# A change to a kernel

A Trainium2 kernel in raw Bass. Each change is traced through the code before it is run; then its result is given, and at the end why.

## The inputs

From the reference program:

~~~python
D_MODEL = 1024
BATCH = 1
SEQ = 256
DEPTH = 2
MIX = D_MODEL
A_WIDTH = MIX // 2
M_WIDTH = MIX - A_WIDTH
A_HEADS = 4
A_DH = A_WIDTH // (2 * A_HEADS)
A_DV = 2 * A_DH
M_HEADS = 4
M_DH = M_WIDTH // M_HEADS
CONV_K = 4
CHUNK = 64
Q_BLOCK = 128
N_BUCKETS = 32
MAX_DIST = 128
D_FF = (7 * D_MODEL) // 2
N_EXPERTS = 8
TOP_K = 2
EPS = 1e-6
IN_SIZES = (A_WIDTH, A_WIDTH, A_WIDTH, M_WIDTH, M_WIDTH, M_WIDTH, M_WIDTH, M_HEADS, M_HEADS)
IN_W = sum(IN_SIZES)
IN_SPLITS = tuple(int(s) for s in np.cumsum(IN_SIZES)[:-1])
kernel_name = "hymba_diffattn_mlstm_moe_trunk"
F32 = jnp.float32
_drawn_inputs = setup_inputs
def setup_inputs(seed: int = 0) -> dict:
    key = jax.random.key(seed)
    ks = jax.random.split(key, 24)
    n_dense = (DEPTH + 1) // 2
    n_moe = DEPTH // 2
    D = D_MODEL
    nrm = jax.random.normal
    gate_b = jnp.stack([
        0.1 * nrm(ks[8], (DEPTH, M_HEADS), F32),
        jnp.linspace(3.0, 6.0, M_HEADS, dtype=F32)[None, :] + 0.1 * nrm(ks[9], (DEPTH, M_HEADS), F32),
    ], axis=1)
    return {
        "x": nrm(ks[0], (BATCH, SEQ, D), F32),
        "c": nrm(ks[1], (BATCH, D), F32),
        "rel_bias": 0.5 * nrm(ks[2], (N_BUCKETS, A_HEADS), F32),
        "ada_w": 0.5 * D ** -0.5 * nrm(ks[3], (DEPTH, D, 6 * D), F32),
        "ada_b": 0.02 * nrm(ks[4], (DEPTH, 6 * D), F32),
        "norm_g": 1.0 + 0.05 * nrm(ks[5], (DEPTH, 4, D), F32),
        "w_in": D ** -0.5 * nrm(ks[6], (DEPTH, D, IN_W), F32),
        "gate_b": gate_b,
        "conv_w": CONV_K ** -0.5 * nrm(ks[10], (DEPTH, CONV_K, 2 * M_WIDTH), F32),
        "conv_b": 0.02 * nrm(ks[11], (DEPTH, 2 * M_WIDTH), F32),
        "lam_vec": 0.1 * nrm(ks[12], (DEPTH, 4, A_DH), F32),
        "attn_norm_g": 1.0 + 0.05 * nrm(ks[13], (DEPTH, A_DV), F32),
        "mlstm_norm_g": 1.0 + 0.05 * nrm(ks[14], (DEPTH, M_WIDTH), F32),
        "w_out": MIX ** -0.5 * nrm(ks[15], (DEPTH, MIX, D), F32),
        "ffn_w1": D ** -0.5 * nrm(ks[16], (n_dense, D, D_FF), F32),
        "ffn_w3": D ** -0.5 * nrm(ks[17], (n_dense, D, D_FF), F32),
        "ffn_w2": D_FF ** -0.5 * nrm(ks[18], (n_dense, D_FF, D), F32),
        "router_w": D ** -0.5 * nrm(ks[19], (n_moe, D, N_EXPERTS), F32),
        "moe_w1": D ** -0.5 * nrm(ks[20], (n_moe, N_EXPERTS, D, D_FF), F32),
        "moe_w3": D ** -0.5 * nrm(ks[21], (n_moe, N_EXPERTS, D, D_FF), F32),
        "moe_w2": D_FF ** -0.5 * nrm(ks[22], (n_moe, N_EXPERTS, D_FF, D), F32),
    }
def setup_inputs(seed=0):
    import zlib
    import numpy as np
    out = dict(_drawn_inputs(seed))
    spreads = {}
    factors = {'conv_b': 5.485}
    for name, (base, spread) in spreads.items():
        noise = np.random.default_rng([zlib.crc32(name.encode()), seed]).standard_normal(out[name].shape)
        drawn = base * np.exp(spread * noise) if base else spread * noise
        out[name] = jnp.asarray(drawn.astype(out[name].dtype))
    for name, factor in factors.items():
        out[name] = (out[name] * factor).astype(out[name].dtype)
    return out
~~~

## The kernel

This version passes the check below. Parts that the changes do not touch are left out, as marked.

~~~python
import math
from contextlib import ExitStack
import numpy as np
import concourse.bass as bass
from concourse import mybir
F32 = mybir.dt.float32
F32R = mybir.dt.float32r
I32 = mybir.dt.int32
U32 = mybir.dt.uint32
ACT = mybir.ActivationFunctionType
ALU = mybir.AluOpType
AX = mybir.AxisListType.X
P = 128
S = 256
NT = S // P
D = 1024
KT = D // P
L = 2
H = 4
DH = 64
DFF = 3584
NE = 8
NC = 512
NCH = DFF // NC
N_BUCKETS, MAX_DIST = 32, 128
EPS = 1e-6
NEG = -1e30
RAW = 14
MOE_RAW = 21
SPLIT = 4
QW = 1024
GROUPS = [("gate", 0), ("up", 0)]
# ... lines 33 to 40 left out
W_IN = [("mq", 1536), ("mk", 2048), ("mv", 2560), ("mo", 3072), ("aq", 0), ("ak", 512), ("av", 1024)]
# ... lines 42 to 69 stand in the diff
    k[:, 0:128] = np.eye(P)
# ... lines 71 to 89 left out
def trunk(nc, x, c, rel_bias, ada_w, ada_b, norm_g, w_in, gate_b, conv_w, conv_b, lam_vec, attn_norm_g,
          mlstm_norm_g, w_out, ffn_w1, ffn_w3, ffn_w2, router_w, moe_w1, moe_w3, moe_w2, tables, out):
    with ExitStack() as ctx:
        def sb(name, shape, dt=F32):
            return ctx.enter_context(nc.sbuf_tensor(name, shape, dt))
        sems = {}
        def sem(name):
            if name not in sems:
                sems[name] = ctx.enter_context(nc.semaphore(name))
            return sems[name]
        raw = sb("raw", [P, RAW, QW])
        w_hi = sb("w_hi", [P, SPLIT, QW], F32R)
        w_lo = sb("w_lo", [P, SPLIT, QW], F32R)
        hT_hi = sb("hT_hi", [P, KT, S], F32R)
        hT_lo = sb("hT_lo", [P, KT, S], F32R)
# ... lines 105 to 108 left out
        K = sb("K", [P, 1536])
        grow = sb("grow", [P, 3, D])
        biasT = sb("biasT", [P, H, S])
        colT = sb("colT", [P, 3, P])
        cact = sb("cact", [P, KT])
        cT = sb("cT", [P, KT])
        modcol = sb("modcol", [P, 48])
# ... lines 116 to 118 left out
        gw_hi = sb("gw_hi", [P, KT, 8], F32R)
        gw_lo = sb("gw_lo", [P, KT, 8], F32R)
        gbias = sb("gbias", [H, 4])
        lamc = sb("lamc", [P, 8])
        eps = sb("eps", [P, 1])
        small = sb("small", [P, 64])
        att = sb("att", [P, H, 8])
        area = sb("area", [P, 13568])
        ident, negm, before, iota, ones = (K[:, i * P:(i + 1) * P] for i in range(5))
        onehot = K[0:N_BUCKETS + 1, 640:1024]
        headsel = K[0:H, 1024:1536]
        def part(at, *shape):
            n = int(np.prod(shape))
            v = area[:, at:at + n]
            if len(shape) == 2:
                v = v.rearrange("p (a b) -> p a b", a=shape[0])
            if len(shape) == 3:
                v = v.rearrange("p (a b c) -> p a b c", a=shape[0], b=shape[1])
            return v
        qk = part(0, 2 * H, S)
# ... lines 139 to 145 left out
        aT = part(10496, 2, 384)
# ... lines 147 to 154 stand in the diff
        ytmp1 = part(8192, D)
        ngb = part(9216, 4, D)
# ... lines 157 to 170 stand in the diff
        ranks = routing[:, 0:18].rearrange("p (a b) -> p a b", a=NT)
        sel = routing[:, 18:36].rearrange("p (a b) -> p a b", a=NT)
        gates = routing[:, 36:54].rearrange("p (a b) -> p a b", a=NT)
        lg = routing[:, 54:70].rearrange("p (a b) -> p a b", a=NT)
        top = routing[:, 70:86].rearrange("p (a b) -> p a b", a=NT)
# ... lines 176 to 182 stand in the diff
        PS = ctx.enter_context(nc.psum_tensor("PS", [P, 8, 512], F32))
        scratch = nc.dram_tensor("bias_rows_dram", [H, P, 384], F32)
        def source(p, q):
            kind, l, n = p
            if kind == "ada":
                return ada_w[l].rearrange("(k p) n -> p k n", p=P)[:, 2 * q:2 * q + 2, n * NC:(n + 1) * NC]
            if kind == "in":
                at = W_IN[n][1]
                return w_in[l].rearrange("(k p) n -> p k n", p=P)[:, 2 * q:2 * q + 2, at:at + NC]
            if kind == "out":
                return w_out[l].rearrange("(k p) n -> p k n", p=P)[:, 2 * q:2 * q + 2, n * NC:(n + 1) * NC]
            return hidden_source(ffn_w1[0], ffn_w3[0], ffn_w2[0], n, q)
# ... lines 195 to 200 left out
        def raw_slot(i, wide):
            v = raw[:, i % RAW, :]
            return v if wide else v.rearrange("p (k n) -> p k n", k=2)
# ... lines 204 to 207 left out
        class Pass:
# ... lines 209 to 211 left out
            def _v(self, base, per):
                base += per * NE * self.round
# ... lines 214 to 229 stand in the diff
                return self._v(n, 1)
# ... lines 231 to 237 left out
        def gw_load(eng, n):
            w = w_in[n].rearrange("(k p) n -> p k n", p=P)[:, :, GATE_COL:GATE_COL + 8] if n < L else \
                router_w[0].rearrange("(k p) n -> p k n", p=P)
            eng.dma_start(gw[:], w).then_inc(sem("gw_loaded"), 16)
# ... lines 242 to 254 stand in the diff
                dst = moe_slot(q) if what == "down" else moe_slot(q).rearrange("p (k n) -> p k n", k=2)
                sync.wait_ge(sem("raw_used"), free)
# ... lines 257 to 265 left out
                            sync.wait_ge(sem("hT_lo_done"), TURNS)
# ... lines 267 to 284 left out
                sync.dma_start(out[0, i * P:(i + 1) * P, :], xs[:, i, :]).then_inc(sem("out_stored"), 16)
# ... lines 286 to 314 stand in the diff
                               ).then_inc(sem(f"pool_loaded{i % 2}"), 16)
            rows = len(POOL_ADA) * KT
# ... lines 317 to 322 stand in the diff
            for h in range(H):
                skew = bass.AP(scratch, h * P * 384 + P - 1, [[383, P], [1, S]])
# ... lines 325 to 335 stand in the diff
                    nc.gpsimd.tensor_scalar(row, row, cact[:, k:k + 1], None, ALU.mult).then_inc(sem("pool_scaled"), 1)
                    pool.wait_ge(sem("pool_scaled"), i + 1)
                    nc.gpsimd.tensor_tensor(acc, acc, row, ALU.add).then_inc(sem("pool_added"), 1)
                    pool.wait_ge(sem("pool_added"), i - m)
# ... lines 340 to 350 left out
        def _(act):
# ... lines 352 to 357 stand in the diff
            def after(ins):
                done[0] += 1
                ins.then_inc(sem("act_step"), 1)
                act.wait_ge(sem("act_step"), done[0])
            def hi_quarter(src, w, w_free):
                if w_free is not None:
# ... lines 364 to 371 stand in the diff
                nc.scalar.activation(dst, src, ACT.Sqrt, bias=eps[:, 0:1], scale=scale).then_inc(sem("root_done"), 1)
# ... lines 373 to 387 left out
                    act.wait_ge(sem("turned"), t)
                    if t > 2:
                        act.wait_ge(sem("hT_lo_done"), t - 2)
# ... lines 391 to 403 left out
            nc.scalar.activation(colT[:, 2, 0:10], PS[:, 4, 2 * P:2 * P + 10], ACT.Copy).then_inc(sem("cols_ready"), 1)
            act.wait_ge(sem("bias_rows"), 1)
            nc.scalar.activation(brows, PS[:, 0:4, 0:384], ACT.Copy).then_inc(sem("bias_rows_copied"), 1)
            act.wait_ge(sem("lam_sums"), 1)
            nc.scalar.activation(lamc[:, 0:4], small[:, 8:12], ACT.Exp).then_inc(sem("lam_exp"), 1)
# ... lines 409 to 418 stand in the diff
# ... lines 419 to 425 left out
            def silu_conv(l, half):
                act.wait_ge(sem("conv_done"), 2 * l + half + 1)
                v = qk[:, 4 * half:4 * half + 4, :]
                nc.scalar.activation(v, v, ACT.Silu).then_inc(sem("qk_ready"), 1)
# ... lines 430 to 443 left out
# ... lines 444 to 452 stand in the diff
# ... lines 453 to 488 left out
# ... lines 489 to 495 stand in the diff
                split_turned(lambda k: modA[:, 1, k:k + 1], lambda k: modcol[:, 24 + k:25 + k],
                             ("late_cols_taken", 1) if l else ("ada_taken", 10))
            def extras(ps, q):
                for ch in range(NCH):
                    if q == LAST_Q[("gate", ch)] + SPLIT:
                        act.wait_ge(sem("w_used"), ps.split(LAST_Q[("gate", ch)]))
# ... lines 502 to 515 left out
            act.wait_ge(sem("w_used"), dense.split(PASS_Q - 1))
# ... lines 517 to 549 left out
                            act.wait_ge(sem("w_used"), ps.split(LAST_Q[("up", NCH - 1)]))
# ... lines 551 to 553 left out
                    act.wait_ge(sem("w_used"), ps.split(PASS_Q - 1))
# ... lines 555 to 563 left out
        def _(dve):
            done = [0]
            def after(ins):
                done[0] += 1
                ins.then_inc(sem("dve_step"), 1)
                dve.wait_ge(sem("dve_step"), done[0])
            def lo_quarter(src, w, hi):
                dve.wait_ge(sem("hi_ready"), hi)
# ... lines 572 to 578 stand in the diff
                dve.wait_ge(sem("root_done"), roots[0])
                after(nc.vector.reciprocal(dst, src))
            def normalise():
                for i in range(NT):
                    invert_root(small[:, 4 + i:5 + i], small[:, 2 + i:3 + i])
                    nc.vector.tensor_scalar(xn[:, i, :], xs[:, i, :], small[:, 4 + i:5 + i], None,
                                            ALU.mult).then_inc(sem("xn_ready"), 1)
            turns = [0]
            def split_turned():
                for b in range(4):
                    turns[0] += 1
# ... lines 590 to 614 stand in the diff
                after(nc.vector.tensor_tensor(grow[:, g, half], PS[:, bank, :], grow[:, g, half], ALU.add))
                return nc.vector.tensor_tensor(grow[:, g, half], grow[:, g, half], ngb[:, gain, half], ALU.mult)
            def mod_columns(l, n, count, bank):
                c = slice(4 * n, 4 * (n + count))
                after(nc.vector.tensor_tensor(modcol[:, c], PS[:, bank, c],
                                              colT[:, 1, 48 * l + c.start:48 * l + c.stop], ALU.add))
            def mod_scale(l, sub):
                at, s = 8 * (4 * l + 2 * sub), 8 * (1 + 3 * sub)
# ... lines 623 to 660 stand in the diff
                    dve.wait_ge(sem("gates_done"), n)
                after(nc.vector.tensor_copy(gw_hi[:], gw[:]))
# ... lines 663 to 669 stand in the diff
# ... lines 670 to 742 left out
            def mixer(l):
# ... lines 744 to 761 stand in the diff
# ... lines 762 to 781 left out
                for i in range(NT):
                    nc.vector.tensor_tensor(heads(xn[:, i, 0:NC]), heads(xn[:, i, 0:NC]),
                                            wide(small[:, 24 + 4 * i:28 + 4 * i]), ALU.mult)
                    nc.vector.tensor_tensor(heads(xn[:, i, NC:D]), heads(xn[:, i, NC:D]),
                                            wide(mroot[:, 4 * i:4 * i + 4]), ALU.mult).then_inc(sem("mixed_ready"), 1)
                split_turned()
# ... lines 788 to 798 stand in the diff
                    if q == LAST_Q[("up", ch)] + SPLIT:
                        dve.wait_ge(sem("w_used"), ps.split(LAST_Q[("up", ch)]))
# ... lines 801 to 804 left out
                    if q == turn_after(ch) + SPLIT:
                        dve.wait_ge(sem("sT_hi_done"), ps.chunk(ch))
                        for b in range(ps.blocks):
                            ins = nc.vector.tensor_tensor(sT_lo[:, :, b * P:(b + 1) * P],
# ... lines 809 to 828 stand in the diff
                    ada_take(n - 1)
# ... lines 830 to 839 left out
            nxt = 0
            for g in range(len(GROUPS)):
                for q in range(4):
# ... lines 843 to 849 stand in the diff
# ... lines 850 to 861 left out
# ... lines 862 to 869 stand in the diff
# ... lines 870 to 875 left out
            nc.vector.tensor_tensor(sel[:, :, 0:NE], pick[:, 0], pick[:, 1], ALU.add).then_inc(sem("sel_ready"), 1)
# ... lines 877 to 936 left out
        def _(pe):
            def three(dst, a_hi, a_lo, b_hi, b_lo, start, stop):
                nc.tensor.matmul(dst, a_hi, b_hi, start=start, stop=False, skip_group_check=True)
                nc.tensor.matmul(dst, a_hi, b_lo, start=False, stop=False, skip_group_check=True)
                return nc.tensor.matmul(dst, a_lo, b_hi, start=False, stop=stop, skip_group_check=True)
# ... lines 942 to 947 left out
            def turn(src_sem, counts):
# ... lines 949 to 951 left out
                    pe.wait_ge(sem("hT_lo_done"), turned[0])
                if turned[0] == 8:
                    pe.wait_ge(sem("ada_taken"), 10)
                if turned[0] == 12:
                    pe.wait_ge(sem("late_rows_taken"), 3)
                for b in range(4):
                    for j in range(2):
                        for i in range(NT):
                            k = 2 * b + j
                            ins = nc.tensor.transpose(PS[:, b, j * S + i * P:j * S + (i + 1) * P],
# ... lines 962 to 983 stand in the diff
                return ins
# ... lines 985 to 996 stand in the diff
# ... lines 997 to 1016 left out
                    pe.wait_ge(sem("conv_done"), 2 * l + m + 1)
                else:
                    pe.wait_ge(sem("in_out"), 5 * l + m - 1)
            def mlstm_logits(l, h):
# ... lines 1021 to 1023 left out
# ... lines 1024 to 1030 stand in the diff
                hs = headsel[:, h * P:(h + 1) * P]
# ... lines 1032 to 1034 left out
                mm(PS[:, 4, S:384], ident, negm, False, True).then_inc(sem("decay_logits"), 1)
                mm(PS[:, 5, 0:S], qk[:, H + h, 0:P], qk[:, h, :])
                mm(PS[:, 5, S:384], qk[:, H + h, P:S], qk[:, h, P:S]).then_inc(sem("mqk_done"), 1)
            def mlstm_sums(l, h):
# ... lines 1039 to 1043 left out
                for i in range(NT):
                    for dst, rhs in ((PS[:, 6 + i, h * P:(h + 1) * P], vh),
# ... lines 1046 to 1048 left out
                        else:
                            mm(dst, Sw[:, P:S], rhs(0), True, False)
# ... lines 1051 to 1058 stand in the diff
                    for q in range(4):
                        for h in range(H):
                            if 4 * (n - 4) + q == DECAY_AT[h]:
# ... lines 1062 to 1083 stand in the diff
                            mm(PS[:, 7, 8 * i:8 * i + 4], grows[:, 4, i * P:(i + 1) * P], ident[0:H, 0:H])
# ... lines 1085 to 1087 left out
                for h in range(H + 1):
# ... lines 1089 to 1101 left out
                    if h >= 1:
# ... lines 1103 to 1116 left out
                        for cc in range(2):
                            o = PS[:, 4 + g, 2 * cc * P:2 * (cc + 1) * P]
                            mm(o[:, 0:P], aT[:, cc, 0:P], vh(0))
                            mm(o[:, P:S], aT[:, cc, P:S], vh(0), True, False)
# ... lines 1121 to 1142 stand in the diff
                    pe.wait_ge(sem("sT_lo_done"), ps.chunk(ch))
# ... lines 1144 to 1157 left out
                ins.then_inc(sem("w_used"), 1)
# ... lines 1159 to 1167 left out
            pe.wait_ge(sem("rows_loaded"), 16 * 6)
# ... lines 1169 to 1171 left out
            pe.wait_ge(sem("relb_ready"), 1)
# ... lines 1173 to 1178 left out
            for n in range(4):
                ada_reduce(n)
# ... lines 1181 to 1187 stand in the diff
                ins = columns(acc1[:, LATE_ADA.index((1, n)), :], n, 0)
            ins.then_inc(sem("late_cols_summed"), 1)
            late_rows(2, ((1, 4, 3),))
            pe.wait_ge(sem("x_added"), 4)
# ... lines 1192 to 1198 stand in the diff
            mm(PS[:, 6, 24:32], before, sel[:, 1, 0:NE], False, True)
            mm(PS[:, 6, 32:40], ones, sel[:, 0, 0:NE], True, False)
            mm(PS[:, 6, 32:40], ones, sel[:, 1, 0:NE], False, True).then_inc(sem("ranks_done"), 1)
# ... lines 1202 to 1260 left out
~~~

## The check

Each version is built for the chip and then run in the instruction-level simulator with its race detector on. The run must end, and the outputs must be finite and agree with the reference within bounds. A version can fail by a data race, a semaphore race, a deadlock, NaN or inf, wrong values, a read of memory that it has not written, or a refusal by the build. The simulator fills memory that was never written with NaN and refuses most reads of bytes that still belong to an earlier tile. The race detector takes semaphore waits and drains, with what follows from them, as order. Queue order serves between TensorE's matmuls and transposes, except in the row-tile case below; on another engine it does not order a compute instruction's write after an earlier compute instruction's read, whatever the distance. It also counts as data races, when nothing orders them, two engines on one PSUM bank and 32-partition quadrant, reads included; two matmuls from different row tiles of one tiling mode into one bank and quadrant; and two Pool instructions in which different Q7 cores both read or both write the same 16 partitions, the cores being counted from each operand's start partition. A wait on an engine's compute instruction covers its earlier compute instructions. Most reads of SBUF or PSUM bytes last written under another tensor's name are refused, padding included.

## Change 1, to the kernel above

~~~diff
--- before.py
+++ after.py
@@ -42,28 +42,40 @@
 GATE_COL = 3584
 FEATURE_MAJOR = ("mq", "mk", "aq", "ak")
 DECAY_AT = (1, 3, 5, 7)
-PLAN = [("ada", 0, n) for n in range(4)]
-PLAN += [("in", 0, i) for i in range(len(W_IN))] + [("out", 0, 0), ("out", 0, 1)]
+ADA_BESIDE = {0: 4, 1: 5, 5: 6}
+POOL_ADA = (7, 8, 9)
+ADA_ORDER = [0, 1, 2, 3, 4, 5, 7, 8, 9, 6]
 LATE_ADA = [(0, 10), (0, 11)] + [(1, n) for n in range(12)]
-_a = 0
-for _i in range(len(GROUPS)):
-    PLAN += [("ffn", 0, _i)]
-    if _i % 3 != 2:
-        PLAN += [("ada", *LATE_ADA[_a])]
-        _a += 1
-assert _a == len(LATE_ADA)
-POOL_ADA = (4, 5, 6, 7, 8, 9)
 TURNS = 4 * 6
-PLAN += [("in", 1, i) for i in range(len(W_IN))] + [("out", 1, 0), ("out", 1, 1)]
+def plan():
+    late = iter(LATE_ADA)
+    for n in range(4):
+        for q in range(4):
+            yield ("ada", 0, n), q
+    for l in range(L):
+        for n in range(len(W_IN)):
+            for q in range(4):
+                if l == 0 and n in ADA_BESIDE:
+                    yield ("ada", 0, ADA_BESIDE[n]), q
+                yield ("in", l, n), q
+        for n in range(2):
+            for q in range(4):
+                yield ("out", l, n), q
+        if l == 0:
+            for i in range(len(GROUPS)):
+                for q in range(4):
+                    yield ("ffn", 0, i), q
+                if i % 3 != 2:
+                    p = ("ada", *next(late))
+                    for q in range(4):
+                        yield p, q
+PLAN = list(plan())
 RAW_AT, SPLIT_AT = {}, {}
-_r = _w = 0
-for _p in PLAN:
-    RAW_AT[_p] = _r
-    _r += 4
+for _p, _q in PLAN:
+    RAW_AT[_p, _q] = len(RAW_AT)
     if _p[0] != "ada":
-        SPLIT_AT[_p] = _w
-        _w += 4
-RAW_MOE, SPLIT_MOE = _r, _w
+        SPLIT_AT[_p, _q] = len(SPLIT_AT)
+RAW_MOE, SPLIT_MOE = len(RAW_AT), len(SPLIT_AT)
 def shape_constants():
     k = np.zeros((P, 1536), np.float32)
     p = np.arange(P)
@@ -147,8 +159,9 @@
         grows = area[0:H, 8960:8960 + 8 * S].rearrange("p (a b) -> p a b", a=8)
         hidden = part(7168, NT, NC)
         htmp = part(5120, 2, NC)
-        acc0 = part(2048, 2, NC)
-        accp = part(7936, 2, NC)
+        acc0 = part(4096, 2, NC)
+        acc6 = grow[:, 1, 0:NC]
+        accp = [grow[:, 2, 0:NC], grow[:, 2, NC:D], part(7936, NC)]
         acc1 = part(0, len(LATE_ADA), NC)
         pool_w = part(11264, 2, NC)
         ytmp0 = part(6144, D)
@@ -157,14 +170,15 @@
         tabs = part(9216, 3, P)
         lamrow = part(9728, 8, DH)
         brows = part(0, H, 384)
-        relb = area[0:N_BUCKETS + 1, 4096:4608].rearrange("p (a b) -> p a b", a=H)
-        lamp = part(4608, 4, DH)
+        relb = area[0:N_BUCKETS + 1, 2048:2560].rearrange("p (a b) -> p a b", a=H)
+        lamp = part(2560, 4, DH)
         y_sb = part(0, NT, D)
         ye_sb = part(2048, D)
         xg = part(3072, D)
         disp = part(4096, NT, P)
         comb = part(4352, NT, P)
         combT = part(4608, S)
+        lgT = area[0:NE, 4096:4096 + S]
         routing = sb("routing", [P, 160])
         midx = sb("midx", [P, NT, 8], U32)
         flag = sb("flag", [P, 1], I32)
@@ -176,7 +190,6 @@
         topi = routing[:, 86:102].rearrange("p (a b) -> p a b", a=NT)
         pick = routing[:, 102:134].rearrange("p (n a b) -> p n a b", n=2, a=NT)
         tw = routing[:, 134:150]
-        gsb = sb("gsb", [P, NT, 8])
         acol = sb("acol", [P, NT, 8])
         mstat = sb("mstat", [P, 24])
         dn, msq, mroot = mstat[:, 0:8], mstat[:, 8:16], mstat[:, 16:24]
@@ -214,16 +227,16 @@
                 return base if self.e is None else self.e * per + base
             def raw(self, q):
                 if self.e is None:
-                    return RAW_AT[("ffn", 0, q // 4)] + q % 4 + 1
+                    return RAW_AT[("ffn", 0, q // 4), q % 4] + 1
                 return self._v(RAW_MOE + q + 1, PASS_Q)
             def moe_loaded(self, q):
                 return self._v(16 * (q // MOE_RAW + 1), 16 * PASS_Q // MOE_RAW)
             def split(self, q):
                 if self.e is None:
-                    return SPLIT_AT[("ffn", 0, q // 4)] + q % 4 + 1
+                    return SPLIT_AT[("ffn", 0, q // 4), q % 4] + 1
                 return self._v(SPLIT_MOE + q + 1, PASS_Q)
             def split_static(self, q):
-                return (SPLIT_AT[("ffn", 0, 0)] if self.e is None else SPLIT_MOE) + q
+                return (SPLIT_AT[("ffn", 0, 0), 0] if self.e is None else SPLIT_MOE) + q
             def chunk(self, ch):
                 return self._v(self.chunks_before + ch + 1, NCH)
             def expert(self, n=1):
@@ -242,13 +255,11 @@
         block = ctx.enter_context(nc.Block())
         @block.sync
         def _(sync):
-            for p in PLAN:
-                for q in range(4):
-                    r = RAW_AT[p] + q
-                    if r >= RAW:
-                        sync.wait_ge(sem("raw_used"), r - RAW + 1)
-                    wide = p[0] == "ffn" and GROUPS[p[2]][0] == "down"
-                    sync.dma_start(raw_slot(r, wide), source(p, q)).then_inc(sem(f"raw_loaded{r % RAW}"), 16)
+            for r, (p, q) in enumerate(PLAN):
+                if r >= RAW:
+                    sync.wait_ge(sem("raw_used"), r - RAW + 1)
+                wide = p[0] == "ffn" and GROUPS[p[2]][0] == "down"
+                sync.dma_start(raw_slot(r, wide), source(p, q)).then_inc(sem(f"raw_loaded{r % RAW}"), 16)
             def expert_load(e, q, free):
                 w1, w3, w2 = (w[0, bass.ds(e, 1)].rearrange("o a b -> (o a) b") for w in (moe_w1, moe_w3, moe_w2))
                 what = GROUPS[q // 4][0]
@@ -286,29 +297,18 @@
             sync.wait_ge(sem("out_stored"), 16 * NT)
         @block.gpsimd
         def _(pool):
-            for src, t, at in (
-                (attn_norm_g, 2, 0),
-                (mlstm_norm_g.rearrange("l (n p) -> (l n) p", p=P), 2, 2),
-                (norm_g.rearrange("l f (n p) -> (l f n) p", p=P), 0, 0),
-                (ada_b.rearrange("l (n p) -> (l n) p", p=P), 1, 0),
-                (conv_w.rearrange("l f (n p) -> (l f n) p", p=P), 0, 64),
-                (conv_b.rearrange("l (n p) -> (l n) p", p=P), 1, 96),
-            ):
-                n = src.shape[0]
-                pool.dma_start(tabs[at:at + n, t, :], src).then_inc(sem("rows_loaded"), 16)
             pool.dma_start(lamc[0:N_BUCKETS, 4:4 + H], rel_bias).then_inc(sem("rel_loaded"), 16)
+            gw_load(pool, 0)
             pool.dma_start(lamrow, lam_vec.rearrange("l f d -> (l f) d").partition_broadcast(P)
                            ).then_inc(sem("lam_loaded"), 16)
             pool.dma_start(gbias[:], gate_b.rearrange("l t h -> h (l t)"), allow_slow_non_contiguous=True
                            ).then_inc(sem("gbias_loaded"), 16)
-            gw_load(pool, 0)
             def gate_row_loads(l, sub, g, n):
                 at = (2 + 3 * sub) * D
                 pool.dma_start(grow[:, g, :], ada_b[l, at:at + D].partition_broadcast(P)
                                ).then_inc(sem(f"grow_loaded{2 * l + sub}"), 16)
                 pool.dma_start(ngb[:, n, :], norm_g[l, 1 + 2 * sub, :].partition_broadcast(P)
                                ).then_inc(sem(f"grow_loaded{2 * l + sub}"), 16)
-            gate_row_loads(0, 0, 0, 3)
             def ada_row(i):
                 n, k = POOL_ADA[i // KT], i % KT
                 pool.dma_start(pool_w[:, i % 2, :], ada_w[0, k * P:(k + 1) * P, n * NC:(n + 1) * NC]
@@ -317,6 +317,7 @@
             pool.wait_ge(sem("cact_ready"), 1)
             for i in range(2):
                 ada_row(i)
+            gate_row_loads(0, 0, 0, 3)
             pool.wait_ge(sem("bias_rows_copied"), 1)
             pool.dma_start(scratch[:, :, :].rearrange("h p n -> p h n"), brows).then_inc(sem("bias_stored"), 16)
             pool.wait_ge(sem("bias_stored"), 16)
@@ -325,11 +326,9 @@
                 pool.dma_start(biasT[:, h, :], skew).then_inc(sem("bias_loaded"), 16)
             for i in range(rows):
                 m, k = i // KT, i % KT
-                row, acc = pool_w[:, i % 2, :], accp[:, m % 2, :]
+                row, acc = pool_w[:, i % 2, :], accp[m]
                 pool.wait_ge(sem(f"pool_loaded{i % 2}"), 16 * (i // 2 + 1))
                 if k == 0:
-                    if m >= 2:
-                        pool.wait_ge(sem("ada_summed"), 4 + m - 1)
                     nc.gpsimd.tensor_scalar(acc, row, cact[:, k:k + 1], None, ALU.mult).then_inc(sem("pool_scaled"), 1)
                     pool.wait_ge(sem("pool_scaled"), i + 1)
                 else:
@@ -352,6 +351,16 @@
             act.dma_start(cT[:], c.rearrange("b (n p) -> p (b n)", p=P), allow_slow_non_contiguous=True
                           ).then_inc(sem("c_loaded"), 16)
             act.dma_start(K[:], tables).then_inc(sem("tables_loaded"), 16)
+            for src, t, at in (
+                (attn_norm_g, 2, 0),
+                (mlstm_norm_g.rearrange("l (n p) -> (l n) p", p=P), 2, 2),
+                (norm_g.rearrange("l f (n p) -> (l f n) p", p=P), 0, 0),
+                (ada_b.rearrange("l (n p) -> (l n) p", p=P), 1, 0),
+                (conv_w.rearrange("l f (n p) -> (l f n) p", p=P), 0, 64),
+                (conv_b.rearrange("l (n p) -> (l n) p", p=P), 1, 96),
+            ):
+                n = src.shape[0]
+                act.dma_start(tabs[at:at + n, t, :], src).then_inc(sem("rows_loaded"), 16)
             for i in range(NT):
                 act.dma_start(xs[:, i, :], x[0, i * P:(i + 1) * P, :]).then_inc(sem(f"x_loaded{i}"), 16)
             done = [0]
@@ -364,8 +373,8 @@
                     act.wait_ge(sem("w_used"), w_free)
                 nc.scalar.activation(w_hi[:, w % SPLIT, :], src, ACT.Copy).then_inc(sem("hi_ready"), 1)
             def plan_quarter(p, q):
-                w = SPLIT_AT[p] + q
-                r = RAW_AT[p] + q
+                w = SPLIT_AT[p, q]
+                r = RAW_AT[p, q]
                 act.wait_ge(sem(f"raw_loaded{r % RAW}"), 16 * (r // RAW + 1))
                 hi_quarter(raw[:, r % RAW, :], w, w - SPLIT + 1 if w >= SPLIT else None)
             def root(dst, src, n, scale):
@@ -409,10 +418,8 @@
             def evacuate(l, n):
                 name = W_IN[n][0]
                 b = 2 * (n % 2)
-                act.wait_ge(sem("w_used"), SPLIT_AT[("in", l, n)] + 4)
+                act.wait_ge(sem("w_used"), SPLIT_AT[("in", l, n), 3] + 1)
                 two = PS[:, b:b + 2, :]
-                if name in ("mq", "mk"):
-                    return silu_conv(l, 0 if name == "mq" else 1)
                 if name == "aq":
                     ins = nc.scalar.activation(aqT.rearrange("p a b -> p (a b)").rearrange("p (a b) -> p a b", a=2),
                                                two, ACT.Copy, scale=float(DH) ** -0.5)
@@ -444,9 +451,11 @@
             def mixer(l):
                 for n in range(len(W_IN)):
                     for q in range(4):
-                        if q == 3 and n > 0:
+                        if q == 3 and n > 2:
                             evacuate(l, n - 1)
-                        if q == 3 and n == 2:
+                        if q == 0 and n in (3, 4):
+                            silu_conv(l, n - 3)
+                        if q == 1 and n == 2:
                             log_forget(l)
                         for h in range(H):
                             if 4 * (n - 4) + q == DECAY_AT[h] + 3:
@@ -489,7 +498,7 @@
                 for n in range(2):
                     for q in range(4):
                         plan_quarter(("out", l, n), q)
-                act.wait_ge(sem("w_used"), SPLIT_AT[("out", l, 1)] + 4)
+                act.wait_ge(sem("w_used"), SPLIT_AT[("out", l, 1), 3] + 1)
                 norm_tokens(lambda i: PS[:, 4 + 2 * i:6 + 2 * i, :], lambda i: xn[:, i, :].rearrange("p (a b) -> p a b", a=2),
                             None, None)
                 norm_tokens(lambda i: xs[:, i, :], lambda i: xn[:, i, :], ("x_added",) * 2, (4 * l + 1, 4 * l + 2))
@@ -572,7 +581,7 @@
                 nc.vector.tensor_tensor(w_lo[:, w % SPLIT, :], src, w_hi[:, w % SPLIT, :],
                                         ALU.subtract).then_inc(sem("raw_used"), 1)
             def plan_quarter(p, q):
-                lo_quarter(raw[:, (RAW_AT[p] + q) % RAW, :], SPLIT_AT[p] + q, SPLIT_AT[p] + q + 1)
+                lo_quarter(raw[:, RAW_AT[p, q] % RAW, :], SPLIT_AT[p, q], SPLIT_AT[p, q] + 1)
             roots = [0]
             def invert_root(dst, src):
                 roots[0] += 1
@@ -590,25 +599,27 @@
                     dve.wait_ge(sem("hT_hi_done"), turns[0])
                     nc.vector.tensor_tensor(hT_lo[:, 2 * b:2 * b + 2, :], htmp[:, b % 2, :].rearrange("p (k n) -> p k n", k=2),
                                             hT_hi[:, 2 * b:2 * b + 2, :], ALU.subtract).then_inc(sem("hT_lo_done"), 1)
-            def ada_sum(l, n):
-                late = (l, n) in LATE_ADA
-                acc = acc1[:, LATE_ADA.index((l, n)), :] if late else acc0[:, n % 2, :]
-                if not late and n >= 2:
+            def ada_acc(l, n):
+                if (l, n) in LATE_ADA:
+                    return acc1[:, LATE_ADA.index((l, n)), :]
+                return acc0[:, n % 2, :] if n < 6 else acc6
+            def ada_sum(l, n, q):
+                acc = ada_acc(l, n)
+                if l == 0 and q == 0 and 2 <= n < 6:
                     dve.wait_ge(sem("ada_summed"), n - 1)
-                for q in range(4):
-                    r = RAW_AT[("ada", l, n)] + q
-                    dve.wait_ge(sem(f"raw_loaded{r % RAW}"), 16 * (r // RAW + 1))
-                    v = raw_slot(r, False)
-                    for j in range(2):
-                        k = 2 * q + j
-                        if k == 0:
-                            ins = nc.vector.tensor_scalar(acc, v[:, j, :], cact[:, k:k + 1], None, ALU.mult)
-                        else:
-                            ins = nc.vector.scalar_tensor_tensor(acc, v[:, j, :], cact[:, k:k + 1], acc, ALU.mult, ALU.add)
-                        if j == 0:
-                            after(ins)
-                    ins.then_inc(sem("raw_used"), 1)
-                    dve.wait_ge(sem("raw_used"), r + 1)
+                r = RAW_AT[("ada", l, n), q]
+                dve.wait_ge(sem(f"raw_loaded{r % RAW}"), 16 * (r // RAW + 1))
+                v = raw_slot(r, False)
+                for j in range(2):
+                    k = 2 * q + j
+                    if k == 0:
+                        ins = nc.vector.tensor_scalar(acc, v[:, j, :], cact[:, k:k + 1], None, ALU.mult)
+                    else:
+                        ins = nc.vector.scalar_tensor_tensor(acc, v[:, j, :], cact[:, k:k + 1], acc, ALU.mult, ALU.add)
+                    if j == 0:
+                        after(ins)
+                ins.then_inc(sem("raw_used"), 1)
+                dve.wait_ge(sem("raw_used"), r + 1)
             def gate_row(l, n, bank, g, gain):
                 sub, half = (0 if n // 2 == 2 else 1), slice((n % 2) * NC, (n % 2 + 1) * NC)
                 dve.wait_ge(sem(f"grow_loaded{2 * l + sub}"), 32)
@@ -623,38 +634,39 @@
                 return nc.vector.scalar_tensor_tensor(modA[:, sub, :], modcol[:, s:s + 8], 1.0, colT[:, 0, at:at + 8],
                                                       ALU.add, ALU.mult)
             def ada_take(n):
-                dve.wait_ge(sem("ada_summed"), n + 1)
+                dve.wait_ge(sem("ada_summed"), ADA_ORDER.index(n) + 1)
                 if n // 2 == 2:
                     ins = gate_row(0, n, 5, 0, 3)
                 else:
-                    mod_columns(0, n, 1, 0 if n >= 8 else 4)
-                    if n in (3, 9):
+                    c = slice(4 * n, 4 * n + 4)
+                    ins = nc.vector.tensor_tensor(modcol[:, c], PS[:, 0 if n >= 6 else 4, c],
+                                                  colT[:, 1, c], ALU.add)
+                    if n in (3, 6):
+                        after(ins)
                         ins = mod_scale(0, 0 if n == 3 else 1)
-                    else:
-                        ins = nc.vector.tensor_copy(small[:, 62:63], modcol[:, 4 * n:4 * n + 1])
                 ins.then_inc(sem("ada_taken"), 1)
             def late_row(m, l, n, bank, g, gain):
                 dve.wait_ge(sem("late_rows_summed"), m)
                 gate_row(l, n, bank, g, gain).then_inc(sem("late_rows_taken"), 1)
                 dve.wait_ge(sem("late_rows_taken"), m)
-            def conv(l, half):
-                dve.wait_ge(sem("w_used"), SPLIT_AT[("in", l, half)] + 4)
-                if l == 0:
-                    dve.wait_ge(sem("bias_stored"), 16)
-                for tap in range(4):
-                    for j in range(4):
-                        n = 4 * half + j
-                        psv = PS[:, 2 * half + j // 2, (j % 2) * S:(j % 2 + 1) * S]
-                        wt = colT[:, 0, 64 + (4 * l + 3 - tap) * 8 + n:65 + (4 * l + 3 - tap) * 8 + n]
-                        if tap == 0:
-                            ins = nc.vector.tensor_scalar(qk[:, n, :], psv, wt, colT[:, 1, 96 + 8 * l + n:97 + 8 * l + n],
-                                                          ALU.mult, ALU.add)
-                        else:
-                            ins = nc.vector.scalar_tensor_tensor(qk[:, n, tap:S], psv[:, 0:S - tap], wt, qk[:, n, tap:S],
-                                                                 ALU.mult, ALU.add)
-                    if tap < 3:
-                        after(ins)
-                ins.then_inc(sem("conv_done"), 1)
+            def conv(l, half, tap):
+                if tap == 0:
+                    dve.wait_ge(sem("w_used"), SPLIT_AT[("in", l, half), 3] + 1)
+                    if l == 0:
+                        dve.wait_ge(sem("bias_stored"), 16)
+                else:
+                    dve.wait_ge(sem("tap_done"), 3 * (2 * l + half) + tap)
+                for j in range(4):
+                    n = 4 * half + j
+                    psv = PS[:, 2 * half + j // 2, (j % 2) * S:(j % 2 + 1) * S]
+                    wt = colT[:, 0, 64 + (4 * l + 3 - tap) * 8 + n:65 + (4 * l + 3 - tap) * 8 + n]
+                    if tap == 0:
+                        ins = nc.vector.tensor_scalar(qk[:, n, :], psv, wt, colT[:, 1, 96 + 8 * l + n:97 + 8 * l + n],
+                                                      ALU.mult, ALU.add)
+                    else:
+                        ins = nc.vector.scalar_tensor_tensor(qk[:, n, tap:S], psv[:, 0:S - tap], wt, qk[:, n, tap:S],
+                                                             ALU.mult, ALU.add)
+                ins.then_inc(sem("tap_done" if tap < 3 else "conv_done"), 1)
             def split_gates(n, l):
                 dve.wait_ge(sem("gw_loaded"), 16 * (n + 1))
                 if n:
@@ -663,7 +675,7 @@
                 nc.vector.tensor_tensor(gw_lo[:], gw[:], gw_hi[:], ALU.subtract).then_inc(sem("gw_split"), 1)
             zi, zf, lnf, cum, a_row, run_max, stab = (grows[:, i, :] for i in (0, 1, 2, 3, 4, 5, 6))
             def gate_rows_in(l):
-                dve.wait_ge(sem("gate_rows"), l + 1)
+                dve.wait_ge(sem("gates_done"), l + 1)
                 after(nc.vector.memset(grows[:, 7, :], 1.0))
                 nc.vector.tensor_scalar(zi, PS[0:H, 7, 0:S], gbias[:, 2 * l:2 * l + 1], None, ALU.add)
                 nc.vector.tensor_scalar(zf, PS[0:H, 7, S:2 * S], gbias[:, 2 * l + 1:2 * l + 2], None, ALU.add
@@ -744,18 +756,17 @@
                 split_gates(l, l)
                 for n in range(len(W_IN)):
                     for q in range(4):
-                        if q == 3 and n in (1, 2):
-                            conv(l, n - 1)
-                        if q == 1 and n == 1:
-                            dve.wait_ge(sem("gates_done"), l + 1)
-                            nc.vector.tensor_copy(gsb[:], PS[:, 6, 0:16].rearrange("p (a b) -> p a b", a=NT)
-                                                  ).then_inc(sem("gates_copied"), 1)
-                        if q == 2 and n == 2:
+                        for half in range(2):
+                            if 0 <= 4 * (n - half - 1) + q - 3 < 4:
+                                conv(l, half, 4 * (n - half - 1) + q - 3)
+                        if q == 0 and n == 2:
                             gate_rows_in(l)
-                        if q == 1 and n == 3:
+                        if q == 3 and n == 3:
                             gate_chain(l)
-                        if l == 0 and q == 3 and 1 <= n <= 4:
-                            ada_take(4 + n - 1)
+                        if l == 0 and n == 3 and q in (1, 2):
+                            ada_take(3 + q)
+                        if l == 0 and n in ADA_BESIDE:
+                            ada_sum(0, ADA_BESIDE[n], q)
                         if q == 2 and n == 4:
                             dve.wait_ge(sem("gate_cols"), l + 1)
                             nc.vector.tensor_copy(acol[:], PS[:, 7, 0:16].rearrange("p (a b) -> p a b", a=NT)
@@ -788,11 +799,11 @@
                 for n in range(2):
                     for q in range(4):
                         plan_quarter(("out", l, n), q)
+                if l == 0:
+                    for m in (7, 8, 9, 6):
+                        ada_take(m)
                 post(l, 0, lambda i: PS[:, 4 + 2 * i:6 + 2 * i, :], 2 * l)
                 normalise()
-                if l == 0:
-                    ada_take(8)
-                    ada_take(9)
                 split_turned()
             def extras(ps, q):
                 for ch in range(NCH):
@@ -809,20 +820,25 @@
                                                           PS[:, ps.up_bank(b), :].rearrange("p (a b) -> p a b", a=4),
                                                           sT_hi[:, :, b * P:(b + 1) * P], ALU.subtract)
                         ins.then_inc(sem("sT_lo_done"), 1)
+            def relative_bias():
+                nc.vector.memset(relb[32:33, :, :], 1.0)
+                dve.wait_ge(sem("rel_loaded"), 16)
+                nc.vector.tensor_copy(relb[0:N_BUCKETS, :, :],
+                                      lamc[0:N_BUCKETS, 4:4 + H].unsqueeze(2).to_broadcast([N_BUCKETS, H, P])
+                                      ).then_inc(sem("relb_ready"), 1)
+            def lambda_sums():
+                dve.wait_ge(sem("lam_loaded"), 16)
+                lv = lamrow.rearrange("p (a b) d -> p a b d", b=2)
+                after(nc.vector.tensor_tensor(lamp, lv[:, :, 0, :], lv[:, :, 1, :], ALU.mult))
+                nc.vector.tensor_reduce(small[:, 8:12], lamp, AX, ALU.add).then_inc(sem("lam_sums"), 1)
             nc.vector.memset(eps[:], EPS).then_inc(sem("eps_ready"), 1)
-            nc.vector.memset(relb[32:33, :, :], 1.0)
-            dve.wait_ge(sem("rel_loaded"), 16)
-            nc.vector.tensor_copy(relb[0:N_BUCKETS, :, :],
-                                  lamc[0:N_BUCKETS, 4:4 + H].unsqueeze(2).to_broadcast([N_BUCKETS, H, P])
-                                  ).then_inc(sem("relb_ready"), 1)
-            dve.wait_ge(sem("lam_loaded"), 16)
-            lv = lamrow.rearrange("p (a b) d -> p a b d", b=2)
-            after(nc.vector.tensor_tensor(lamp, lv[:, :, 0, :], lv[:, :, 1, :], ALU.mult))
-            nc.vector.tensor_reduce(small[:, 8:12], lamp, AX, ALU.add).then_inc(sem("lam_sums"), 1)
             dve.wait_ge(sem("cact_ready"), 1)
             for n in range(4):
-                ada_sum(0, n)
+                for q in range(4):
+                    ada_sum(0, n, q)
                 if n == 0:
+                    relative_bias()
+                    lambda_sums()
                     normalise()
                     dve.wait_ge(sem("cols_ready"), 1)
                 else:
@@ -843,7 +859,8 @@
                     extras(dense, 4 * g + q)
                     plan_quarter(("ffn", 0, g), q)
                 if g % 3 != 2:
-                    ada_sum(*LATE_ADA[nxt])
+                    for q in range(4):
+                        ada_sum(*LATE_ADA[nxt], q)
                     nxt += 1
             late_row(1, 0, 10, 1, 1, 0)
             late_row(2, 0, 11, 2, 1, 0)
@@ -862,8 +879,10 @@
             mixer(1)
             split_gates(2, None)
             dve.wait_ge(sem("gates_done"), 3)
+            nc.vector.tensor_copy(lgT, PS[0:NE, 6, 0:S]).then_inc(sem("logit_rows"), 1)
             nc.vector.memset(routing[:, 0:54], 0.0)
-            after(nc.vector.tensor_copy(lg, PS[:, 6, 0:16].rearrange("p (a b) -> p a b", a=NT)))
+            dve.wait_ge(sem("logits_turned"), 1)
+            after(nc.vector.tensor_copy(lg, PS[:, 7, 0:16].rearrange("p (a b) -> p a b", a=NT)))
             for i in range(NT):
                 after(nc.vector.max(top[:, i, :], lg[:, i, :]))
                 after(nc.vector.max_index(midx[:, i, :], top[:, i, :], lg[:, i, :]))
@@ -962,22 +981,22 @@
                                                       xn[:, i, k * P:(k + 1) * P], ident)
                     ins.then_inc(sem("turned"), 1)
                     turned[0] += 1
-            def split_ready():
-                pe.wait_ge(sem("hT_lo_done"), turned[0])
+            def split_ready(q=3):
+                pe.wait_ge(sem("hT_lo_done"), turned[0] - 3 + max(q, 1))
             def ada_reduce(n):
-                if n < 4:
-                    pe.wait_ge(sem("raw_used"), RAW_AT[("ada", 0, n)] + 4)
-                    acc = acc0[:, n % 2, :]
+                if n in POOL_ADA:
+                    m = POOL_ADA.index(n)
+                    pe.wait_ge(sem("pool_added"), (KT - 1) * (m + 1))
+                    acc = accp[m]
                 else:
-                    m = n - 4
-                    pe.wait_ge(sem("pool_added"), (KT - 1) * (m + 1))
-                    acc = accp[:, m % 2, :]
+                    pe.wait_ge(sem("raw_used"), RAW_AT[("ada", 0, n), 3] + 1)
+                    acc = acc0[:, n % 2, :] if n < 6 else acc6
                 if n:
-                    pe.wait_ge(sem("ada_taken"), n)
+                    pe.wait_ge(sem("ada_taken"), ADA_ORDER.index(n))
                 if n // 2 == 2:
                     mm(PS[:, 5, :], ones, acc).then_inc(sem("ada_summed"), 1)
                 else:
-                    columns(acc, n, 0 if n >= 8 else 4).then_inc(sem("ada_summed"), 1)
+                    columns(acc, n, 0 if n >= 6 else 4).then_inc(sem("ada_summed"), 1)
             def columns(acc, n, bank):
                 for j in range(4):
                     ins = mm(PS[:, bank, 4 * n + j:4 * n + j + 1], acc[:, j * P:(j + 1) * P], ones[:, 0:1])
@@ -985,12 +1004,13 @@
             def late_rows(first, rows):
                 for m, (l, n, bank) in enumerate(rows):
                     mm(PS[:, bank, :], ones, acc1[:, LATE_ADA.index((l, n)), :]).then_inc(sem("late_rows_summed"), 1)
-            def small_columns(l):
+            def small_rows(l, dsts):
                 pe.wait_ge(sem("gw_split"), l + 1)
-                for i in range(NT):
+                n = 8 // len(dsts)
+                for i, dst in enumerate(dsts):
+                    c = slice(i * n, (i + 1) * n)
                     for k in range(KT):
-                        ins = three(PS[:, 6, 8 * i:8 * i + 8], hT_hi[:, k, i * P:(i + 1) * P], hT_lo[:, k, i * P:(i + 1) * P],
-                                    gw_hi[:, k, :], gw_lo[:, k, :], k == 0, k == KT - 1)
+                        ins = three(dst, gw_hi[:, k, c], gw_lo[:, k, c], hT_hi[:, k, :], hT_lo[:, k, :], k == 0, k == KT - 1)
                 ins.then_inc(sem("gates_done"), 1)
             def token_quarter(w, q, banks):
                 hi, lo = split_view(w)
@@ -1024,7 +1044,7 @@
                 else:
                     pe.wait_ge(sem("qk_ready"), 2 * (l + 1))
                     if l == 0:
-                        pe.wait_ge(sem("ada_taken"), 8)
+                        pe.wait_ge(sem("ada_taken"), 6)
                     else:
                         pe.wait_ge(sem("late_rows_taken"), 6)
                 nm = grows[:, 0, :]
@@ -1051,8 +1071,6 @@
                             ins = mm(dst, Sw[:, S:384], rhs(1), False, True)
                 ins.then_inc(sem("mlstm_sums"), 1)
             def mixer(l):
-                split_ready()
-                small_columns(l)
                 for n, (name, _) in enumerate(W_IN):
                     piece_free(l, n)
                     b = 2 * (n % 2)
@@ -1062,22 +1080,19 @@
                                 mlstm_logits(l, h)
                             if 4 * (n - 4) + q == DECAY_AT[h] + 1:
                                 mlstm_sums(l, h)
-                        w = SPLIT_AT[("in", l, n)] + q
-                        pe.wait_ge(sem("raw_used"), RAW_AT[("in", l, n)] + q + 1)
+                        w = SPLIT_AT[("in", l, n), q]
+                        pe.wait_ge(sem("raw_used"), RAW_AT[("in", l, n), q] + 1)
+                        if n == 0:
+                            split_ready(q)
                         if name in FEATURE_MAJOR:
                             ins = feature_quarter(w, q, b)
                         else:
                             ins = token_quarter(w, q, (b, b + 1))
                         ins.then_inc(sem("w_used"), 1)
-                    if n == 1:
-                        pe.wait_ge(sem("gates_copied"), l + 1)
-                        for t in range(2):
-                            for i in range(NT):
-                                ins = nc.tensor.transpose(PS[0:H, 7, t * S + i * P:t * S + (i + 1) * P],
-                                                          gsb[:, i, 4 * t:4 * t + 4], ident)
-                        ins.then_inc(sem("gate_rows"), 1)
-                    if l == 0 and n < 4:
-                        ada_reduce(4 + n)
+                    if n == 0:
+                        small_rows(l, [PS[0:H, 7, 0:S], PS[0:H, 7, S:2 * S]])
+                    if l == 0 and n in (1, 2):
+                        ada_reduce(3 + n)
                     if n == 3:
                         pe.wait_ge(sem("gate_ready"), l + 1)
                         for i in range(NT):
@@ -1121,22 +1136,24 @@
                             ins = mm(o[:, P:S], aT[:, cc, S:384], vh(1), False, True)
                         ins.then_inc(sem("attn_out"), 1)
                 turn("mixed_ready", (NT * l + 1, NT * l + 2))
-                split_ready()
                 for n in range(2):
                     for q in range(4):
-                        w = SPLIT_AT[("out", l, n)] + q
-                        pe.wait_ge(sem("raw_used"), RAW_AT[("out", l, n)] + q + 1)
+                        w = SPLIT_AT[("out", l, n), q]
+                        pe.wait_ge(sem("raw_used"), RAW_AT[("out", l, n), q] + 1)
+                        if n == 0:
+                            split_ready(q)
                         token_quarter(w, q, (4 + n, 6 + n)).then_inc(sem("w_used"), 1)
-                if l == 0:
-                    ada_reduce(8)
-                    ada_reduce(9)
+                    if l == 0 and n == 0:
+                        for m in (7, 8, 9, 6):
+                            ada_reduce(m)
                 turn("xn_ready", (4 * l + 3, 4 * l + 4))
-                split_ready()
             def hidden_quarter(ps, q):
                 what, ch = GROUPS[q // 4]
                 qq = q % 4
                 w = ps.split_static(q)
                 pe.wait_ge(sem("raw_used"), ps.raw(q))
+                if ps.e is None and q < 4:
+                    split_ready(q)
                 if qq == 0 and what == "up" and ch > 0:
                     pe.wait_ge(sem("sT_lo_done"), ps.chunk(ch - 1))
                 if qq == 0 and what == "down" and ch == NCH - 1:
@@ -1181,7 +1198,7 @@
             mixer(0)
             for q in range(PASS_Q):
                 hidden_quarter(dense, q)
-            pe.wait_ge(sem("raw_used"), RAW_AT[("in", 1, 0)])
+            pe.wait_ge(sem("raw_used"), RAW_AT[("in", 1, 0), 0])
             pe.wait_ge(sem("sT_lo_done"), NCH)
             late_rows(0, ((0, 10, 1), (0, 11, 2)))
             for n in (0, 1, 2, 3, 6, 7, 8, 9):
@@ -1192,7 +1209,12 @@
             late_rows(3, ((1, 5, 4), (1, 10, 5), (1, 11, 7)))
             turn("xn_ready", (5, 6))
             mixer(1)
-            small_columns(2)
+            split_ready()
+            small_rows(2, [PS[0:NE, 6, 0:S]])
+            pe.wait_ge(sem("logit_rows"), 1)
+            for i in range(NT):
+                ins = nc.tensor.transpose(PS[:, 7, 8 * i:8 * i + 8], lgT[:, i * P:(i + 1) * P], ident[0:NE, 0:NE])
+            ins.then_inc(sem("logits_turned"), 1)
             pe.wait_ge(sem("sel_ready"), 1)
             mm(PS[:, 6, 16:24], before, sel[:, 0, 0:NE])
             mm(PS[:, 6, 24:32], ones, sel[:, 0, 0:NE], True, False)
~~~

### Trace

1. The hunks in order.
- Plan: PLAN becomes (piece, quarter) pairs. Ada pieces 4, 5, 6 are interleaved with "in" pieces 0, 1, 5; the Pool keeps 7, 8, 9.
- Buffers: acc0 moves to 4096..5119, acc6 is grow[:,1,0:512], accp is grow[:,2] in two halves plus area 7936..8447. relb moves to 2048, lamp to 2560, lgT is area[0:8, 4096:4352]. gsb goes.
- Sync loop follows PLAN. The tabs loads move from Pool to Act. gate_row_loads(0,0,0,3) moves after two ada_row loads. The wait on ada_summed in the Pool loop goes.
- Act: evacuate only for n > 2, silu_conv at n = 3, 4 q = 0, log_forget at n = 2 q = 1.
- DVE: ada_sum per quarter, ada_take by ADA_ORDER, conv per tap with tap_done, gate_rows_in waits on gates_done, logits copied through lgT.
- PE: ada_reduce, small_rows, split_ready(q), logits turned into bank 7.

2. Raw ring in layer 0. Ada 0..3 take r = 0..15. Then r = 16 is ada4 q0, 17 in0 q0, 18 ada4 q1, up to 23 in0 q3; in1 with ada5 takes 24..31; in2 32..35, in3 36..39, in4 40..43, in5 with ada6 44..51, in6 52..55, out 56..63. Does DVE bump raw_used in this order? In mixer, `ada_sum(0, ADA_BESIDE[n], q)` stands in the loop before the elided plan_quarter. ada_sum ends in `dve.wait_ge(sem("raw_used"), r + 1)`, so for r = 16 it waits for 17, which needs exactly 17 earlier increments. The order matches the plan. The layer 1 mixer has l = 1 and skips ada. The dense loop emits ffn g, then ada, as before.

3. Ada accumulators. acc0 with n = 4 uses half 0 and `dve.wait_ge(sem("ada_summed"), n - 1)` = 3, the reduction of n = 2. n = 5 waits for 4, the reduction of n = 3. Both come from PE before its mixer. n = 6 uses acc6 with no wait. grow[:,1] is otherwise loaded by a later gate_row_loads, on unseen Pool lines; that load must follow ada_reduce(6). gate_row_loads(0,1,1,...) belongs to sub 1 of layer 0. Pool lines 340 to 350 are left out; they are unchanged, so whatever order they had is retained. The question stays open for step 13.

4. acc0 at 4096..5119 during mixer 0. qk covers 0..2047. Lines 139 to 145 hide the layout of 2048..10495, but the old accp at 7936..8959 was live through Pool's sum during mixer 0 and is now only 7936..8447. Old acc0 at 2048..3071 was free before the mixer. Is 4096..5119 free until ada_reduce(5) after in2? aqT and akT are evacuated at n = 5 and 6, V pieces from n = 3 on. Old relb and lamp occupied 4096..4863 and shared no time with qk. ada_reduce(5) is issued after in2 on PE, and evacuate(2) occurs at Act n = 3, q = 3, waiting for w_used of in2 only; it may overlap ada_reduce(5)'s read only if mv lives at 4096. mv's place is unseen; htmp at 5120..6143 and hidden at 7168..8191 show nothing about it. The accumulators read by ones-matmul of ada5 must precede that write, which the hidden view decides. Evacuation waits at q = 3 of n = 3, which also follows hi_quarter q0..q2 of in3; these wait only on w_used of quarters up to in2. So no strict order to ada_reduce(5) is printed.

5. relb at 2048..2559 and lamp at 2560..2815. brows is 0..1535, tabs 9216..9599, lamrow 9728..10239, new acc0 4096..5119. All are disjoint. acc1 is 0..7167 but used late. relative_bias runs after ada_sum(0,0), and PE waits `relb_ready`. Before its tabs work PE waits rows_loaded 96 = six loads of 16, now from Act; six remain. Does PE need ada_reduce(0) before relb? The tail reads rows_loaded, relb_ready, then ada_reduce. DVE ada_sum(0,0,*) needs only raw and cact, so no cycle.

6. ngb is 9216..13311, pool_w 11264..12287. gate_row_loads(0,0,0,3) writes ngb[:,3] = 12288..13311, outside pool_w and tabs. grow[:,0] is free of accp, which is grow[:,2]. aT is 10496..11263. The Pool accumulates m = 0, 1, 2 into three separate places, so the removed wait closes. Memory of name grow is one tensor, and each half is fully written at k = 0.

7. ada_taken counts. ADA_ORDER 0,1,2,3,4,5,7,8,9,6. PE ada_reduce(4) after in1 waits taken 4; ada_reduce(5) after in2 waits 5. DVE takes 4 at n = 3 q = 1 and 5 at q = 2. Is there a cycle? PE ada_reduce(5) precedes in3 on PE. DVE at n = 3, q = 1 waits ada_summed 5, from PE after in1: fine. DVE has done in3 q0 by then. That needs hi_ready for in3 q0, whose w_free is the use of in2 q0: fine. PE then needs ada_taken 5, met after q = 1's take. DVE at q = 2 waits ada_summed 6, needing in2 done and take 4: both met. Act at n = 3 q = 0 silu_conv(0) waits conv_done 1. conv half 0 tap t stands at 4(n-1)+q-3 = t: n = 1 q = 3, then n = 2 q = 0, 1, 2. conv_done 1 comes at n = 2 q = 2, before in2 q2's split, so Act is not needed beyond in2 q2. Half 1: n = 2 q = 3, n = 3 q = 0, 1, 2. Act waits for conv_done 2 at n = 4 q = 0. PE piece_free(2) waits conv_done 1 before in2 q0 (bank 0, 1). DVE reaches n = 2 q = 2 needing to have split in2 q0 and q1, with w slots free from in1: w = 8, 9 need uses of 4, 5. Closed. piece_free(3) needs conv_done 2 at DVE n = 3 q = 2; but ada_take(5) sits at n = 3 q = 2 after conv, and ada_reduce(5) precedes in3 on PE. Closed. conv tap 0 half 0 at n = 1 q = 3 waits w_used of in0 q3; half 1 waits in1 q3, PE-only after. Closed. Tap order: tap_done waits 1, 2, 3 then 4, 5, 6 are met by one engine in order.

8. Gates. small_rows runs after in0, writing bank 7 rows 0..3; gates_done 1. gate_rows_in at DVE n = 2 q = 0 reads bank 7. log_forget at Act n = 2 q = 1 waits for it; DVE needs hi of in2 q0 only afterwards. gate_chain at n = 3 q = 3 precedes PE's wait on gate_ready after in3: DVE has in3 q3 to split after the chain, no cycle. Before mixer 1, late_rows puts (1,11) into bank 7. `late_row` takes it with late_rows_taken 6. small_rows(1) writes bank 7 after in0, where the old kernel wrote bank 7 only after in1 and after `gates_copied`. That old wait followed DVE inside mixer(1), after the takes. Now small_rows(1) needs gw_split 2, raised by split_gates(1,1) inside DVE's mixer(1). split_gates stands first in mixer, after the late_row takes unless one of them stands in mixer; DVE must split in0 anyway. turn at 12 waits `late_rows_taken` 3 and the takes of 4 to 6 lie on hidden DVE lines, probably before mixer(1).

9. Bank 7 in layer 0: small_rows after in0, no prior readers in flight on that bank is visible in the prologue. Bank 5 with ada_reduce(4) and (5): ada5 waits taken 5, so gate_row(4) has left bank 5. Bank 4 held columns taken before. Ada 7, 8, 9, 6 write bank 0, columns 28..39 and 24..27, after out0 q3, while turn("mixed_ready") wrote banks 0..3 and `split_ready(3)` waits hT_lo_done of the full turn; hT_hi reads of bank 0 precede it. ada_taken waits 6, 7, 8, 9. DVE takes after splitting all out quarters; PE blocks between out0 and out1 at ada_reduce(8), waiting ada_taken 7. DVE must split out1 q0..q3 first, whose w slots need uses of out0 q0..q3: `w - SPLIT + 1`, all issued before the block. Act's hi likewise. No deadlock. raw loads r - 14 + 1 need only DVE. mod_scale(0,1) waits for piece 6, last: right.

10. mlstm_logits for l = 0, h = 0 waits ada_taken 6, met at DVE n = 3 q = 2. turn at turned 8 waits ada_taken 10, met before normalise. Before, 8 and 9 were taken after; now earlier. ada_take(7) reads modcol only its columns; mod_scale needs after(ins) with ada_take(7)'s write: modcol 28..31 comes from three takes before, ordered by the ada_summed chain, since PE waits ada_taken before each sum.

11. split_ready(q): q = 0 and 1 wait turned - 2, q = 2 turned - 1, q = 3 turned. A turn has four blocks of two k each, quarter q uses k = 2q, 2q+1. Needed for q is turned - 3 + q; q = 0 gets one more. TURNS bookkeeping is unchanged. Between turns, the PSUM banks 0..3: turn b writes bank b and the xn transposition reaches hT_hi and hT_lo by Act and DVE. In mixer, in0 q0 writes `b = 0`: banks 0, 1 with hT_lo_done turned - 2, meaning blocks 0 and 1 drained from banks 0, 1. That explains max(q,1). For dense q < 4, the gate pass's banks are on hidden lines; bank 0, 1 for gate are plausible. `token_quarter(..., (4+n, 6+n))` is in banks 4..7: at l = 0, the attention groups' readers were waited through mixed_ready.

12. Logits: small_rows(2) writes PS[0:8, 6, 0:256]; the copy into lgT waits on gates_done 3, the transposes to bank 7 columns 0..15 on logit_rows, and the read by DVE on logits_turned. PE's first matmul in bank 6 after is behind sel_ready. lgT at 4096 on partitions 0..7: its bytes in mixer 1 are dead after attention; ye_sb is 2048..3071, disp 4096 is written later than the transposes by DVE. In bank 7, post(1) readers of out sums are done before xn_ready. Transpose of [8,128] into [128,8] with an 8x8 ident is legal. M = 8 stationary and N = 256 moving fit one bank. For small_rows with l: c = 0:4 and 4:8 of gw, 4 columns each, both start groups in bank 7 closed one after another. f32r stationary of 4 columns is like the 8 columns moving before.

13. The tabs loads on Act against Pool-queue ordering: Act's loads are waited by rows_loaded at 96 on PE; ngb (0,0,3) is disjoint from tabs. acc6 and accp in grow[:,1] and grow[:,2]: the later grow loads stand on hidden Pool lines; those that fill ngb 1 and 2 at 10240..12287, which overlaps aT and pool_w, sit after mixer 0's attention at least. A wait on mixed-phase completion would not cover ada_reduce(6) after out0, but a wait on x_added or ada_taken would. The printed lines do not decide.

14. Forecast. The new semaphore counts, banks and schedules close. The riskiest new accesses are acc6 in grow[:,1] against its later load, and acc0 at 4096 against the evacuation of mv; neither is contradicted by a printed line. The raw_used order at the interleaved quarters closes by `dve.wait_ge(sem("raw_used"), r + 1)`. A pass is the likelier result, with a data race as the main alternative.

Verdict before the run: it passes the check (chance of passing: 66 in 100).

### Result

The version passed the check.

## Why change 1 passed

A near version deadlocked:

~~~text
DeadlockException: Deadlock detected!
simulate(): machine quiescent with 40 timeline(s) still parked — deadlock:
  core 0 I-157: parked on SemWait { wait: SyncWait { sync_type: semaphore, id: 114, ant_name: Some("raw_used"), wait_mode: sem_ge_imm, wait_value: Some(46), wait_reg: None }, receive_overhead_ns: 0 }
  core 0 I-2178: parked on SemWait { wait: SyncWait { sync_type: semaphore, id: 155, ant_name: Some("x_added"), wait_mode: sem_ge_imm, wait_value: Some(2), wait_reg: None }, receive_overhead_ns: 8 }
[cut]
~~~

From that version to this one (the hunks that bear on the fault; 5 others are left out):

~~~diff
--- before.py
+++ after.py
@@ -766,6 +764,6 @@
                         if q == 3 and n == 3:
                             gate_chain(l)
-                        if l == 0 and q == 1 and 3 <= n <= 5:
-                            ada_take((4, 5, 7)[n - 3])
+                        if l == 0 and n == 3 and q in (1, 2):
+                            ada_take(3 + q)
                         if l == 0 and n in ADA_BESIDE:
                             ada_sum(0, ADA_BESIDE[n], q)
@@ -802,6 +800,7 @@
                     for q in range(4):
                         plan_quarter(("out", l, n), q)
-                        if l == 0 and n == 1 and q > 0:
-                            ada_take((8, 9, 6)[q - 1])
+                if l == 0:
+                    for m in (7, 8, 9, 6):
+                        ada_take(m)
                 post(l, 0, lambda i: PS[:, 4 + 2 * i:6 + 2 * i, :], 2 * l)
                 normalise()
@@ -1046,5 +1045,5 @@
                     pe.wait_ge(sem("qk_ready"), 2 * (l + 1))
                     if l == 0:
-                        pe.wait_ge(sem("ada_taken"), 8)
+                        pe.wait_ge(sem("ada_taken"), 6)
                     else:
                         pe.wait_ge(sem("late_rows_taken"), 6)
@@ -1093,6 +1092,6 @@
                     if n == 0:
                         small_rows(l, [PS[0:H, 7, 0:S], PS[0:H, 7, S:2 * S]])
-                    if l == 0 and 1 <= n < 4:
-                        ada_reduce((4, 5, 7)[n - 1])
+                    if l == 0 and n in (1, 2):
+                        ada_reduce(3 + n)
                     if n == 3:
                         pe.wait_ge(sem("gate_ready"), l + 1)
@@ -1146,5 +1145,5 @@
                         token_quarter(w, q, (4 + n, 6 + n)).then_inc(sem("w_used"), 1)
                     if l == 0 and n == 0:
-                        for m in (8, 9, 6):
+                        for m in (7, 8, 9, 6):
                             ada_reduce(m)
                 turn("xn_ready", (4 * l + 3, 4 * l + 4))
~~~

The deciding place is the PE wait in `mlstm_logits`. For l = 0 it stands before the first logits, at in4 q1 (`DECAY_AT[0]` = 1), and it guards banks 4 and 5, which earlier takes read. Takes 0 to 3 give 4. `if l == 0 and n == 3 and q in (1, 2):` gives 5 and 6, so `pe.wait_ge(sem("ada_taken"), 6)` is met before in4.

The near version waited for 8 there. Its takes `(4, 5, 7)[n - 3]` came at n = 3, 4, 5, q = 1, so they reached 7 at most. The eighth, piece 8, came in out1 q1, which lies behind that wait. The code alone makes this a cycle.

The message fits, though its printed part does not show the wait on ada_taken. A raw_used of 46 is the wait before the sync load of r = 59 (59 - 14 + 1); the PE wait for in5 q0 has the same value (45 + 1) but lies behind the wait on ada_taken. I-157 is likely sync, so the count stood at 45: ada6 q0 done, in5 q0 not. Act likely stopped at n = 5, q = 0, where `DECAY_AT[h] + 3` gives 4; its body is left out. The x_added wait for 2 is downstream.

A value of 7 would likely have hung too, since piece 7 was taken at n = 5, q = 1 (not run). With piece 7 behind out0, where its columns go to bank 0, only pieces 4 and 5 are left to await besides the first four.

On a chip. No chip run of this version is shown, and a pass in the simulator leaves that open.

The trace in hindsight. The forecast was right. Step 10 decided it: "waits ada_taken 6, met at DVE n = 3 q = 2", with step 7 supplying the schedule of takes. Step 10 gave this one line and did not name it as the riskiest wait; step 14 chose acc6 and acc0 instead. One statement in step 10 is false: `mod_scale(0, 1)` does not need piece 7's columns 28..31. Its `s` is 8 * (1 + 3) = 32, so it reads modcol 32..39, which pieces 8 and 9 write; the same chain of ada_taken and ada_summed orders those takes before it, so the forecast is unharmed. Steps 3, 4, 8, 11 and 13 rested partly on left-out lines: the place of mv, the later load of grow[:,1], the late takes and the banks of the gate pass. The pass settles, for the simulator, that these raise no race or wrong value there; it does not print the lines that order them.

To carry over. When takes are moved or reordered in a pipelined schedule, recount for each wait on their semaphore how many increments the other engine can issue before it depends on work behind that wait.
